# A change to a kernel

A Trainium2 kernel in raw Bass. Each change is traced through the code before it is run; then its result is given, and at the end why.

## The inputs

From the reference program:

~~~python
D_MODEL = 1024
BATCH = 1
SEQ = 256
DEPTH = 1
GDN_HEADS = 8
GDN_HEAD_DIM = 128
GDN_WIDTH = GDN_HEADS * GDN_HEAD_DIM
SSD_HEADS = 16
SSD_HEAD_DIM = 64
SSD_WIDTH = SSD_HEADS * SSD_HEAD_DIM
SSD_GROUPS = 2
SSD_STATE = 128
BC_WIDTH = SSD_GROUPS * SSD_STATE
MIX_WIDTH = GDN_WIDTH + SSD_WIDTH
CONV_K = 7
CHUNK = 64
N_EXPERTS = 16
EXPERT_FF = 512
EC_FACTOR = 2
EPS = 1e-6
DT_MIN = 1e-3
DT_MAX = 0.1
CONV_CH = 3 * GDN_WIDTH + SSD_WIDTH + 2 * BC_WIDTH
GATE_CH = GDN_WIDTH + SSD_WIDTH
SCALAR_CH = 4 * GDN_HEADS + 2 * SSD_HEADS
PROJ_OUT = CONV_CH + GATE_CH + SCALAR_CH
F32 = jnp.float32
DEPTH_2 = 2
BLOCK = 128
NEG = -1e30
MLA_HEADS = 8
MLA_Q_RANK = 256
MLA_KV_RANK = 128
MLA_NOPE = 64
MLA_ROPE = 32
MLA_V = 64
MLA_WIDTH = MLA_HEADS * MLA_V
ROPE_THETA = 10000.0
SWA_HEADS = 8
SWA_KV_HEADS = 2
SWA_GROUP = SWA_HEADS // SWA_KV_HEADS
SWA_HEAD_DIM = 64
SWA_WINDOW = 128
SWA_WIDTH = SWA_HEADS * SWA_HEAD_DIM
SWA_KV_WIDTH = SWA_KV_HEADS * SWA_HEAD_DIM
N_BRANCH = 3
def setup_inputs(seed=0):
    out = dict(first_inputs(seed))
    for name, value in second_inputs(seed + 1).items():
        if name != "x":
            out[name + "_2"] = value
    return out
def setup_inputs(seed=0):
    import zlib
    import numpy as np
    out = dict(_drawn_inputs(seed))
    spreads = {}
    factors = {'conv_b': 3.408,
     'gdn_norm_w': 4.728,
     'ssd_D': 5.606,
     'ssd_norm_w': 3.967,
     'norm2_w': 3.921,
     'b_ada_2': 2.773,
     'g_q_2': 8.0,
     'g_kv_2': 3.103,
     'sink_2': 28.578,
     'lam_k1_2': 8.0,
     'lam_k2_2': 19.842,
     'lam_q2_2': 2.817,
     'g_sub_2': 3.165}
    for name, (base, spread) in spreads.items():
        noise = np.random.default_rng([zlib.crc32(name.encode()), seed]).standard_normal(out[name].shape)
        drawn = base * np.exp(spread * noise) if base else spread * noise
        out[name] = __import__('jax').numpy.asarray(drawn.astype(out[name].dtype))
    for name, factor in factors.items():
        out[name] = (out[name] * factor).astype(out[name].dtype)
    return out
~~~

## The kernel

This version passes the check below. Parts that the changes do not touch are left out, as marked.

~~~python
import math
from contextlib import ExitStack
import concourse.bass as bass
from concourse import mybir
import numpy as np
P = 128
F32 = mybir.dt.float32
F32R = mybir.dt.float32r
ALU = mybir.AluOpType
ACT = mybir.ActivationFunctionType
AX_X = mybir.AxisListType.X
EPS = 1e-6
T = 256
TT = T // P
D = 1024
DK = D // P
GH, GD = 8, 128
# ... lines 18 to 20 left out
CONV_CH = 3 * GH * GD + SH * SP_ + 2 * SG * P
CT = CONV_CH // P
GATE_CH = GH * GD + SH * SP_
SCAL = 4 * GH + 2 * SH
NSC = 2 * GH + 2 * SH
NSB = NSC + 2 * GH
SQ = 32
QN = P // SQ
# ... lines 29 to 35 left out
HS, KVS, DS = 8, 2, 64
HD, DD = 4, 64
# ... lines 38 to 43 left out
BIAS_W = 3 * P
# ... lines 45 to 48 left out
COLW = 512
# ... lines 50 to 57 left out
MODS = 3 * DK
V_GSUB = V_BADA + L2 * MODS
V_C = V_GSUB + L2
class Steps:
    def __init__(self, sem, names):
        self.sem, self.names, self.n = sem, names.split(), 0
    def at(self, name, r=0):
        return r * len(self.names) + self.names.index(name) + 1
    def one(self, name):
        due = self.names[self.n % len(self.names)]
        assert due == name, (due, name)
        self.n += 1
        return 1
# ... lines 71 to 135 left out
def hybrid_kernel(nc, A, out, scratch):
# ... lines 137 to 142 left out
    with ctx:
        def sem(name):
            return ctx.enter_context(nc.semaphore(name))
# ... lines 146 to 151 left out
        bank = [ctx.enter_context(nc.psum_tensor(f"bank{i}", [P, 512], F32)) for i in range(8)]
# ... lines 153 to 160 left out
        xT, xT_r = twin("xT", DK, T)
        cols = sb("cols", 4 * P)
# ... lines 163 to 171 left out
        with ExitStack() as st:
# ... lines 173 to 195 left out
            ntmp = sb("ntmp", 2, 512, where=st)
# ... lines 197 to 199 left out
            with ExitStack() as s2:
                rows = sb("rows", 4, P, where=s2)
# ... lines 202 to 204 left out
            with ExitStack() as s2:
                gates = sb("gates", TT, GATE_CH, where=s2)
# ... lines 207 to 214 left out
            LT = ring[2][:].rearrange("p (h i n) -> p h i n", h=GH, i=4)
            qkd = ring[3][:].rearrange("p (h i n) -> p h i n", h=GH, i=4)
            nsq = [ring[3][:, i * 512:(i + 1) * 512] for i in range(8)]
            work4 = ring[RING - 1][:]
            E = [four(work4, 512 * i) for i in range(4)]
# ... lines 220 to 223 left out
            Yc, Xc = [free[:, i * 1024:(i + 1) * 1024].rearrange("p (h c d n) -> p h c d n", h=GH, c=TT, d=2) for i in range(2)]
# ... lines 225 to 238 left out
        bias = sb("bias", HS + HD, BIAS_W, where=post)
# ... lines 240 to 308 left out
        blocks, inverses = (nc.dram_tensor(n, (P, SQ * SQ), F32, kind="Internal").ap() for n in ("blocks", "inverses"))
        def block_rows(v, d, q):
            return bass.AP(tensor=v.tensor, offset=(d * 64 + q * 16) * SQ * SQ, ap=[[SQ, SQ], [SQ * SQ, GH * TT], [1, SQ]])
        load_x, load_eye, load_tri, load_rows, load_small = map(sem, ("load_x", "load_eye", "load_tri", "load_rows", "load_small"))
# ... lines 313 to 355 left out
        front_pe = Steps(sem("front_pe"), "cols x0 x1 x2 x3 scal cs rows")
        front_act = Steps(sem("front_act"), "rms n0 n1 n2 n3 n4 n5 n6 n7 beta lnd eg ed")
        front_dve = Steps(sem("front_dve"), "cols xn0 xn1 g gc done halves rows")
# ... lines 359 to 361 left out
        conv_in = Steps(sem("conv_in"), "copy")
# ... lines 363 to 366 left out
        gate_pe = Steps(sem("gate_pe"), "block")
        gate_act = Steps(sem("gate_act"), "block")
        norm_sq = Steps(sem("norm_sq"), "pair")
        norm_pe = Steps(sem("norm_pe"), "pair")
        norm_act = Steps(sem("norm_act"), "pair")
        norm_dve = Steps(sem("norm_dve"), "pair")
        nat_pe = Steps(sem("nat_pe"), "bank")
        nat_out = Steps(sem("nat_out"), "bank")
        NAT = [(vnat, VT0, t, q) for t in range(TT) for q in range(2)] \
            + [(xnat, XT0, t, q) for t in range(TT) for q in range(2)] \
            + [(bnat, BT0, 0, 0)] \
            + [(knat, KT0, t, q) for t in range(TT) for q in range(2)]
        kq_pe, e_act, lt_dve = Steps(sem("kq_pe"), "kq decay"), Steps(sem("e_act"), "E"), Steps(sem("lt_dve"), "LT qkd")
        blocks_out, blocks_in, inv_out, inv_in = map(sem, ("blocks_out", "blocks_in", "inv_out", "inv_in"))
        lt_pool = Steps(sem("lt_pool"), "diagonal")
        inv_dve = Steps(sem("inv_dve"), "V XY")
        gdn_pool = [Steps(sem(f"gdn_pool{s}"), "X Y") for s in range(2)]
        gdn_pe = [Steps(sem(f"gdn_pe{s}"), "P5 X5 Y5 P6 Y6 u S K2 Q2 u2 o") for s in range(2)]
# ... lines 385 to 391 left out
        ssdh_pe, ssdh_act = Steps(sem("ssdh_pe"), "cb"), Steps(sem("ssdh_act"), "cb")
# ... lines 393 to 399 stand in the diff
        mix_act = Steps(sem("mix_act"), "gdn ssd")
# ... lines 401 to 412 left out
        rt_act = Steps(sem("rt_act"), "n0 n1 n2 rms exp hi0 hi1 affT")
# ... lines 414 to 426 left out
        ln_act = Steps(sem("ln_act"), "n0 n1 n2 n3")
# ... lines 428 to 477 left out
        UNITS = 8
# ... lines 479 to 484 stand in the diff
            c = V_CW + j // V_CW_TILE * P + j % V_CW_TILE * CT + n
            return cols[:, c:c + 1]
        block = ctx.enter_context(nc.Block())
        @block.sync
        def _(sp):
            sp.dma_start(xres[:], A["x"][0].rearrange("(t p) d -> p t d", p=P)).then_inc(load_x, 16)
            sp.dma_start(eye[:], A["tri"][:, 0, :]).then_inc(load_eye, 16)
            for i, (name, at, lo, n) in enumerate(ROW_LOADS):
                sp.dma_start(rows[at % P:at % P + n, at // P, :], A[name + "_rows"][lo:lo + n, :]).then_inc(load_rows, 16)
            sp.dma_start(wscal[:], A["w_in"][0].rearrange("(k p) n -> p k n", p=P)[:, :, PROJ - SCAL:PROJ]
                         ).then_inc(load_small, 16)
            for dst, name in ((brow, "dtb"), (arow, "alog"), (drow, "ssd_D")):
                lo = 0
                for part in (A[name] if isinstance(A[name], list) else [A[name]]):
                    n = part.shape[-1]
                    sp.dma_start(dst[:, lo:lo + n], part.to_broadcast([P, n])).then_inc(load_small, 16)
                    lo += n
            for n, (name, _, _, nk, _, w) in enumerate(plan):
# ... lines 503 to 506 left out
                for i, src in enumerate(parts(plan[n])):
                    dst = ring[slot[n]][:, i * nk * w:(i + 1) * nk * w]
                    if not isinstance(plan[n][1], tuple):
                        dst = dst.rearrange("p (k n) -> p k n", k=nk)
                    sp.dma_start(dst, src).then_inc(landed[slot[n]], 16)
# ... lines 512 to 527 left out
        def _(pe):
            taken = [0]
            def take(name):
                n = taken[0]
                taken[0] += 1
                got, _, _, nk, _, w = plan[n]
                assert got == name, (got, name)
                nk *= len(parts(plan[n]))
                pe.wait_ge(landed[slot[n]], arrived(n))
                return ring[slot[n]][:, 0:nk * w].rearrange("p (k n) -> p k n", k=nk)
            pending = []
            def block_read():
                pending.append((used, 1))
# ... lines 541 to 558 left out
            def mm(o, lhsT, rhs, start=True, stop=True):
                return release(nc.tensor.matmul(o, lhsT, rhs, start=start, stop=stop))
# ... lines 561 to 570 left out
            last.then_inc(front_pe.sem, front_pe.one("cols"))
# ... lines 572 to 585 left out
            def conv_tiles(pair, w, j):
                b = pair % 4
                if pair >= 4:
                    pe.wait_ge(conv_in.sem, 2 * (pair - 4) + 2)
# ... lines 590 to 595 left out
            def norm_pair(i):
                pe.wait_ge(norm_sq.sem, i + 1)
                if i == 0:
                    pe.wait_ge(front_dve.sem, front_dve.at("rows"))
                    pe.wait_ge(front_act.sem, front_act.at("beta"))
                if i >= 4:
                    pe.wait_ge(norm_act.sem, i - 3)
                mm(bank[4 + i % 4][:, 0:T], TRI["ones"], nsq[i][:, 0:T])
                mm(bank[4 + i % 4][:, T:2 * T], TRI["ones"], nsq[i][:, T:2 * T]).then_inc(norm_pe.sem, 1)
            for n in range(CONV_CH // COLW):
# ... lines 606 to 616 left out
                if n == 3:
                    pe.wait_ge(front_dve.sem, front_dve.at("halves"))
                    for c in range(TT):
                        last = tr(bank[5][0:2 * NSC, c * P:(c + 1) * P], halves_r[:, c, :].bitcast(F32))
# ... lines 621 to 646 stand in the diff
                    kc = cT[:, KT0 + h, c * P:(c + 1) * P]
                    mm(bank[KQ[h % 4]][:, c * P:(c + 1) * P], kc, kc)
                    last = mm(bank[KQ[h % 4]][:, (2 + c) * P:(3 + c) * P], kc, cT[:, QT0 + h, c * P:(c + 1) * P])
                last.then_inc(kq_pe.sem, kq_pe.one("kq"))
                if h >= 4:
                    pe.wait_ge(e_act.sem, e_act.at("E", h - 4))
# ... lines 653 to 658 left out
            def nat_bank(i):
                dst, t0, t, q = NAT[i]
                b = i % 4
                if i == 0:
                    pe.wait_ge(conv_out.sem, CT)
                    pe.wait_ge(lt_dve.sem, lt_dve.at("qkd", 4))
                if i in (1, 2, 3):
                    pe.wait_ge(*((lt_dve.sem, lt_dve.at("qkd", 5)) if i == 1 else (e_act.sem, e_act.at("E", i + 2))))
                if i >= 4:
                    pe.wait_ge(nat_out.sem, i - 3)
                for j in range(4):
# ... lines 670 to 680 stand in the diff
            gate_block(2)
            for i in range(9, 13):
                nat_bank(i)
# ... lines 684 to 691 stand in the diff
            def ada_rows(n, r):
# ... lines 693 to 699 stand in the diff
                    pe.wait_ge(ada_act.sem, n)
                for k in range(DK):
                    j = k % 4
                    last = mm(bank[6][32 * j:32 * j + 32, :], ccol[:, k:k + 1].to_broadcast([P, 32]), w[:, k, :], k < 4, k >= 4)
                last.then_inc(ada_pe.sem, ada_pe.one("rows"))
# ... lines 705 to 715 stand in the diff
                for d in range(2):
                    b = bank[1 + u % 2 + 3 * d]
                    mm(b[:], eye_r[:, 0, :], nmask_r[:, d, :].unsqueeze(1).to_broadcast([P, 2 * TT, P]), True, False)
                    for j in range(2):
                        col = 2 * GH + d * SH + 2 * u + j
# ... lines 721 to 729 stand in the diff
                    pe.wait_ge(gdn_pool[s].sem, gdn_pool[s].at("Y", r))
                    if r:
                        pe.wait_ge(d_.sem, d_.at("o", r - 1))
# ... lines 733 to 740 stand in the diff
                    for i in range(4):
                        last = mm(q4(B_[s], i), Yf[s][:, i, :], G[s][:, i, :])
                    last.then_inc(p_.sem, p_.one("X5"))
# ... lines 744 to 751 stand in the diff
                    pe.wait_ge(a_.sem, a_.at("X5", r))
                    for i in range(4):
                        last = mm(q4(A_[s], i), LT[:, h, i, :], X[s][:, i, :])
                    last.then_inc(p_.sem, p_.one("P6"))
                for s in range(2):
                    p_, d_, a_ = gdn_pe[s], gdn_dve[s], gdn_act[s]
                    pe.wait_ge(d_.sem, d_.at("G6", r))
# ... lines 759 to 772 stand in the diff
                for s in range(2):
# ... lines 774 to 776 left out
                    for i, (c, d) in enumerate(FIRST):
                        last = mm(q4(A_[s], i), knat[:, c, h * GD:(h + 1) * GD], LT[:, h, i, :])
                    last.then_inc(p_.sem, p_.one("S"))
                for s in range(2):
# ... lines 781 to 783 left out
                    for i, (c, d) in enumerate(SECOND):
                        last = mm(q4(B_[s], i), cT[:, KT0 + h, c * P:(c + 1) * P], LT[:, h, 2 + i, :])
# ... lines 786 to 1006 left out
            def at(pair, *index):
                return [v[index] for v in pair]
# ... lines 1009 to 1146 left out
                            last.then_inc(tq_pe.sem, tq_pe.one("bank"))
# ... lines 1148 to 1220 left out
                        last.then_inc(ot_pe.sem, ot_pe.one("bank"))
# ... lines 1222 to 1238 left out
                        last.then_inc(ot_pe.sem, ot_pe.one("bank"))
# ... lines 1240 to 1265 left out
                        last.then_inc(yt_pe.sem, yt_pe.one("bank"))
# ... lines 1267 to 1285 left out
        def _(act):
            n_chain = [0]
            def link(ins):
                n_chain[0] += 1
                ins.then_inc(act_chain, 1)
                act.wait_ge(act_chain, n_chain[0])
            def f(o, i, fn, scale=1.0, bias=0.0, **kw):
                return nc.scalar.activation(o, i, fn, scale=scale, bias=bias, **kw)
# ... lines 1294 to 1301 left out
            act.wait_ge(front_dve.sem, front_dve.at("cols"))
# ... lines 1303 to 1307 left out
            f(ccol[:], cols[:, V_C:V_C + DK], ACT.Silu).then_inc(c_ready, 1)
# ... lines 1309 to 1313 left out
            link(f(arow[:], arow[:], ACT.Exp))
            link(f(sa[:], sz[:], ACT.Abs))
            link(f(sa[:], sa[:], ACT.Exp, scale=-1.0))
            f(sl[:], sa[:], ACT.Ln, bias=1.0).then_inc(front_sl, 1)
            def conv_silu(n):
# ... lines 1319 to 1322 left out
                f(cT[:, n, :], acc[:, n % 4, :], ACT.Silu).then_inc(conv_out.sem, 1)
# ... lines 1324 to 1337 stand in the diff
                    act.wait_ge(conv_pe.sem, n // 2 + 1)
# ... lines 1339 to 1341 left out
                f(raw[:, i, 3:3 + T], bank[n // 2 % 4][:, n % 2 * T:(n % 2 + 1) * T], ACT.Copy
                  ).then_inc(conv_in.sem, conv_in.one("copy"))
                act.wait_ge(conv_in.sem, n + 1)
                f(acc[:, i, :], raw[:, i, 0:T], ACT.Identity, scale=cols[:, V_CW + n:V_CW + n + 1],
                  bias=cols[:, V_CB + n:V_CB + n + 1]).then_inc(conv_tap0.sem, 1)
                if n == 2:
                    act.wait_ge(front_dve.sem, front_dve.at("gc"))
                    f(lnd[:], lnd[:], ACT.Ln).then_inc(front_act.sem, front_act.one("lnd"))
                    f(eg[:], gc[:], ACT.Exp).then_inc(front_act.sem, front_act.one("eg"))
                    f(ed[:], ed[:], ACT.Exp).then_inc(front_act.sem, front_act.one("ed"))
                if n >= 3:
# ... lines 1353 to 1366 stand in the diff
                if dst is bnat:
                    o, v = dst[:], bank[i % 4][:].rearrange("p (a n) -> p a n", a=2)
# ... lines 1369 to 1374 stand in the diff
                if h >= 4:
                    act.wait_ge(lt_dve.sem, lt_dve.at("qkd", h - 4))
                for c in range(TT):
                    for d in range(2):
                        i = 2 * c + d
                        last = f(E[h % 4][:, i, :], bank[DECAY[h % 4]][:, i * P:(i + 1) * P], ACT.Exp,
                                 bias=nbias[:, c, d * GH + h:d * GH + h + 1])
# ... lines 1382 to 1394 stand in the diff
                    h = 2 * r + s
                    act.wait_ge(gdn_dve[s].sem, gdn_dve[s].at("o", r))
                    for t in range(TT):
# ... lines 1398 to 1418 stand in the diff
                for s, h, p_, d_, a_, o_ in each():
                    act.wait_ge(d_.sem, d_.at("us", r))
                    f(U[s][:, 0:2, :], bank[6 + s][:, 0:2 * P].rearrange("p (i n) -> p i n", i=2), ACT.Copy
                      ).then_inc(a_.sem, a_.one("u"))
                for s, h, p_, d_, a_, o_ in each():
                    act.wait_ge(p_.sem, p_.at("S", r))
                    f(LT[:, h, 2:4, :], bank[3 * s][:, 0:2 * P].rearrange("p (i n) -> p i n", i=2), ACT.Copy
                      ).then_inc(a_.sem, a_.one("S"))
                for s, h, p_, d_, a_, o_ in each():
                    act.wait_ge(p_.sem, p_.at("Q2", r))
                    for i, (c, d) in enumerate(((1, 0), (0, 1))):
                        last = f(QS[s][:, c, :], bank[6 + s][:, i * P:(i + 1) * P], ACT.Copy,
                                 scale=eg[:, c, d * GH + h:d * GH + h + 1])
# ... lines 1432 to 1442 left out
            def state_copy(v):
                act.wait_ge(ssds_pe.sem, ssds_pe.at("h", v))
                f(hst[v % 2], bank[3][:], ACT.Copy).then_inc(ssds_act.sem, 1)
            ssd_exps(0)
            act.wait_ge(ssdh_pe.sem, 1)
            f(cbs.rearrange("p g n -> p (g n)"), bank[0][:], ACT.Copy).then_inc(ssdh_act.sem, ssdh_act.one("cb"))
# ... lines 1449 to 1453 left out
            f(r_, r_, ACT.Exp, scale=-0.5).then_inc(mix_act.sem, mix_act.one("gdn"))
            def mix_copy(i):
                act.wait_ge(mixT_pe.sem, i + 1)
                b = bank[i % 4 if i >= 4 else 0]
                if i < 4:
                    f(mixT[:, 2 * i:2 * i + 2, :], b[:].rearrange("p (a n) -> p a n", a=2), ACT.Copy,
                      scale=cols[:, V_GDN:V_GDN + 1]).then_inc(mixT_act.sem, 1)
# ... lines 1461 to 1476 left out
            f(r_, r_, ACT.Exp, scale=-0.5).then_inc(mix_act.sem, mix_act.one("ssd"))
# ... lines 1478 to 1501 left out
            f(small[:, 6:8], small[:, 6:8], ACT.Exp, scale=-0.5).then_inc(rt_act.sem, rt_act.one("rms"))
            act.wait_ge(rt_act.sem, rt_act.at("rms"))
            def high_part(t):
                f(xn2[:, t, :], xres[:, t, :], ACT.Copy, scale=small[:, 6 + t:7 + t])
                f(xn2_hi[:, t, :], xres[:, t, :], ACT.Copy, scale=small[:, 6 + t:7 + t]).then_inc(rt_act.sem, rt_act.one(f"hi{t}"))
# ... lines 1507 to 1513 left out
            f(affT[0:NE, :], bank[5][0:NE, 0:T], ACT.Copy).then_inc(rt_act.sem, rt_act.one("affT"))
            for k in range(DK):
                act.wait_ge(gat_pe.sem, k + 1)
                f(xsT[:, k, :], bank[4 + k % 4][:], ACT.Copy, scale=n2_rows[:, k:k + 1]).then_inc(gat_act.sem, 1)
            act.wait_ge(pre_dve.sem, pre_dve.at("lam"))
            f(lsum[:], lsum[:], ACT.Exp).then_inc(pre_act.sem, pre_act.one("lam"))
            def bias_out(h):
                act.wait_ge(pre_pe.sem, pre_pe.at(f"b{h}"))
                f(bias[:, h, :], bank[3 + 3 * (h % 2)][:, 0:BIAS_W], ACT.Copy).then_inc(pre_act.sem, pre_act.one(f"b{h}"))
            for gi in range(NE // EG):
# ... lines 1524 to 1529 left out
                f(hid[:, gi % 2, :], bank[0][:], ACT.Silu).then_inc(ex_act.sem, ex_act.one("silu"))
# ... lines 1531 to 1534 left out
                f(hidT[:, gi % 2, :], bank[2][:], ACT.Copy).then_inc(ex_act.sem, ex_act.one("hT"))
# ... lines 1536 to 1539 left out
                f(ysb[gi][:, 512:1024], bank[5][:], ACT.Copy).then_inc(ex_act.sem, ex_act.one("y1"))
# ... lines 1541 to 1559 left out
            def ln_copies(l, t):
                for i in range(2):
                    act.wait_ge(ln_pe.sem, ln_pe.at(f"x{2 * t + i}", l))
                    for j in range(4):
                        k = 4 * i + j
                        last = f(xT[:, k, t * P:(t + 1) * P], bank[2 * t + i][:, j * P:(j + 1) * P], ACT.Identity,
                                 scale=s_col[:, l, k:k + 1], bias=modc[:, l * MODS + k:l * MODS + k + 1])
# ... lines 1567 to 1579 left out
            for l in range(L2):
                for b in range(3):
# ... lines 1582 to 1602 left out
                    if b == 0:
# ... lines 1604 to 1616 left out
                        for i in range(8):
                            act.wait_ge(tq_pe.sem, 8 * l + i + 1)
                            dst = qmT if i < 4 else kmT
                            f(dst[0:QK_M, 2 * (i % 4):2 * (i % 4) + 2, :], bank[i % 2][0:QK_M, :].rearrange("p (a n) -> p a n", a=2),
                              ACT.Copy).then_inc(tq_act.sem, tq_act.one("bank"))
                        if n_b:
                            act.wait_ge(bo_dve.sem, 4 * n_b)
                        for t in range(TT):
                            act.wait_ge(gt_pe.sem, groups(n_b) + t + 1)
                            f(gs[:, t, 0:512], bank[2 + t][:], ACT.Tanh, scale=0.5).then_inc(gt_act.sem, gt_act.one("group"))
                    def token_extras(t):
                        r = 2 * n_b + t
                        if b == 1:
                            act.wait_ge(un_max.sem, 8 * n_b + 4 * t + 4)
                            f(smx[:, t, :], smx[:, t, :], ACT.Exp).then_inc(to_act.sem, to_act.one("t"))
# ... lines 1632 to 1638 left out
                    def heads_out(i):
# ... lines 1640 to 1644 left out
                        f(o, bank[4 + i][:].rearrange("p (a n) -> p a n", a=o.shape[1]), ACT.Copy,
                          scale=g_sub[:, l:l + 1] if b == 2 else 1.0).then_inc(ot_act.sem, ot_act.one("bank"))
                    def z_out():
                        for t in range(TT):
                            act.wait_ge(gt_pe.sem, groups(n_b) + t + 1)
                            f(z[b % 2][:, t, :], bank[6 + t][:], ACT.Silu).then_inc(gt_act.sem, gt_act.one("group"))
# ... lines 1651 to 1657 left out
                    for it in range(UNITS + 1):
                        if it < UNITS:
# ... lines 1660 to 1665 left out
                            for m in range(2):
                                src = bank[u % 2][:, m * T:(m + 1) * T] if b == 0 else prob[:, u % 2, m, :]
                                last = f(prob[:, u % 2, m, :], src, ACT.Exp, scale=SCALE_M if b == 0 else 1.0,
                                         bias=nmx[:, u % 2, m:m + 1], accum_out=ssum[:, t, 2 * i + m:2 * i + m + 1])
# ... lines 1670 to 1672 left out
                        if it >= 1:
# ... lines 1674 to 1678 left out
                            f(probT[:, u % 2, 0:w_], bank[2 + u % 2][:, 0:w_], ACT.Copy).then_inc(un_pT.sem, un_pT.one("unit"))
# ... lines 1680 to 1699 left out
                      ).then_inc(yt_act.sem, yt_act.one("bank"))
# ... lines 1701 to 1716 left out
        def _(dve):
            n_chain = [0]
            def link(ins):
                n_chain[0] += 1
                ins.then_inc(dve_chain, 1)
                dve.wait_ge(dve_chain, n_chain[0])
# ... lines 1723 to 1730 left out
            def inverse(v):
                link(nc.vector.reciprocal(v, v))
# ... lines 1733 to 1736 left out
            dve.wait_ge(front_pe.sem, front_pe.at("cols"))
            for i, n in enumerate(ROWS_IN):
                last = nc.vector.tensor_copy(cols[:, i * P:i * P + n], bank[7][:, i * P:i * P + n])
            last.then_inc(front_dve.sem, front_dve.one("cols"))
# ... lines 1741 to 1747 left out
            both = [P, TT, NSC]
            ts(sz[:, :, NSC:NSB], scal[:, :, 0:2 * GH], -1.0, None, ALU.mult)
            tt(sz[:, :, 0:NSC], scal[:, :, 2 * GH:SCAL], brow[:].unsqueeze(1).to_broadcast(both), ALU.add).then_inc(front_sz, 1)
# ... lines 1751 to 1774 left out
            nc.vector.tensor_copy(nmask_r[:].rearrange("p (c d) n -> p c (d n)", c=TT),
                                  tri[:, 4:6, :].rearrange("p d n -> p (d n)").unsqueeze(1).to_broadcast([P, TT, 2 * P])
                                  ).then_inc(masks_in, 1)
            def normed(i):
                dve.wait_ge(norm_act.sem, i + 1)
                v = cT[:, 2 * i:2 * i + 2, :]
                tt(v, v, nsq[i].rearrange("p (a n) -> p a n", a=2), ALU.mult).then_inc(norm_dve.sem, 1)
            for n in conv_mine(False):
                if n == 12:
                    dve.wait_ge(front_pe.sem, front_pe.at("rows"))
                    nc.vector.tensor_copy(gT_r[0:2 * NSC].rearrange("p c n -> p (c n)"), bank[5][0:2 * NSC, 0:T]
                                          ).then_inc(front_dve.sem, front_dve.one("rows"))
                dve.wait_ge(conv_tap0.sem, n + 1)
                for j in range(1, CONV_K):
                    ins = stt(out=acc[:, n % 4, :], in0=raw[:, n % 4, j:j + T], scalar=tap(n, j), in1=acc[:, n % 4, :],
                              op0=ALU.mult, op1=ALU.add)
# ... lines 1791 to 1798 stand in the diff
                kq = bank[KQ[h % 4]][:].rearrange("p (a c n) -> p a c n", a=2, c=TT)
                for a, dst in ((0, LT), (1, qkd)):
                    tt(cd(dst[:, h]), kq[:, a].unsqueeze(2).to_broadcast([P, TT, 2, P]), cd(E[h % 4]), ALU.mult
                       ).then_inc(lt_dve.sem, lt_dve.one(("LT", "qkd")[a]))
            def sub(v, off, *dims):
                return bass.AP(tensor=v.tensor, offset=v.offset + off, ap=[list(v.ap[0])] + [list(x) for x in dims])
            link(nc.vector.memset(V, 0.0))
            nc.vector.memset(sub(V, 0, [SQ + 1, SQ]), 1.0)
            dve.wait_ge(blocks_in, 32)
            link(nc.vector.tensor_copy(Uin[64:128, :].rearrange("p (a b) -> p a b", a=SQ),
                                       Uraw[64:128, :].rearrange("p (a b) -> p b a", a=SQ)))
            link(ts(sub(V, 1, [2 * SQ + 2, SQ // 2]), sub(Uin, 1, [2 * SQ + 2, SQ // 2]), -1.0, None, ALU.mult))
            for n in (2, 4, 8):
# ... lines 1812 to 1832 left out
                link(nc.vector.tensor_reduce(sub(V, n, [step, nb], [SQ, n], [1, n]), terms, AX_X, ALU.add, negate=True))
            n, m = SQ // 2, SQ // 4
            for c0, nk in ((0, m), (m, n)):
                cube = sub(prod, 0, [m * nk, n], [nk, m], [1, nk])
                link(tt(cube, sub(Uin, n, [SQ, n], [0, m], [1, nk]), sub(V, n * (SQ + 1) + c0, [0, n], [1, m], [SQ, nk]), ALU.mult))
                link(nc.vector.tensor_reduce(sub(T1, c0, [n, n], [1, m]), cube, AX_X, ALU.add))
            for r0, nk in ((0, n), (m, m)):
                cube = sub(prod, 0, [n * nk, m], [nk, n], [1, nk])
                link(tt(cube, sub(V, r0 * (SQ + 1), [SQ, m], [0, n], [1, nk]), sub(T1, r0 * n, [0, m], [1, n], [n, nk]), ALU.mult))
                last = nc.vector.tensor_reduce(sub(V, n + r0 * SQ, [SQ, m], [1, n]), cube, AX_X, ALU.add, negate=True)
                if r0 == 0:
                    link(last)
            last.then_inc(inv_dve.sem, inv_dve.one("V"))
            dve.wait_ge(inv_in, 16 * 2 * QN)
            for src, dst, d in ((Yc, Xc, 0), (Xc, Yc, 1)):
                last = nc.vector.transpose(dst[:, :, :, d, :].rearrange("p h c n -> p (h c) n"),
                                           src[:, :, :, d, :].rearrange("p h c n -> p (h c) n"))
            last.then_inc(inv_dve.sem, inv_dve.one("XY"))
            dve.wait_ge(gate_act.sem, 8)
            dve.wait_ge(nat_out.sem, 13)
            for r in range(GH // 2):
# ... lines 1854 to 1856 left out
                def masked(s, b):
# ... lines 1858 to 1877 stand in the diff
                        last = ts(LT[:, h, i, :], bank[6 + s][:, i * P:(i + 1) * P], bed[:, i, i * GH + h:i * GH + h + 1],
# ... lines 1879 to 1971 left out
            for i in range(CAP // 8):
                dst = work if i % 2 == 0 else affT
# ... lines 1974 to 2186 left out
                        ins.then_inc(os_dve.sem, os_dve.one("bank"))
# ... lines 2188 to 2252 left out
        def _(pool):
            n_chain = [0]
            def link(ins):
                n_chain[0] += 1
                ins.then_inc(pool_chain, 1)
                pool.wait_ge(pool_chain, n_chain[0])
            prod = late[0][:].rearrange("p (a n) -> p a n", a=2)
            for n in conv_mine(True):
                pool.wait_ge(conv_tap0.sem, n + 1)
                for j in range(1, CONV_K):
                    link(nc.gpsimd.tensor_scalar(prod[:, j % 2], raw[:, n % 4, j:j + T], tap(n, j), None, ALU.mult))
                    ins = nc.gpsimd.tensor_tensor(acc[:, n % 4, :], acc[:, n % 4, :], prod[:, j % 2], ALU.add)
                    if j < CONV_K - 1:
# ... lines 2266 to 2279 stand in the diff
            pool.wait_ge(inv_dve.sem, inv_dve.at("V"))
# ... lines 2281 to 2290 stand in the diff
                    h, p_, o_ = 2 * r + s, gdn_pe[s], gdn_pool[s]
                    for src, dst, step, read in ((Xc, Xf, "X", "P5"), (Yc, Yf, "Y", "Y5")):
                        if r:
                            pool.wait_ge(p_.sem, p_.at(read, r - 1))
                        nc.gpsimd.tensor_tensor(dst[s].rearrange("p i (q n) -> p i q n", q=QN),
                                                src[:, h].rearrange("p c d n -> p (c d) n").unsqueeze(2).to_broadcast([P, 4, QN, SQ]),
                                                own.rearrange("p (q n) -> p q n", q=QN).unsqueeze(1).to_broadcast([P, 4, QN, SQ]),
# ... lines 2298 to 2390 left out
~~~

## The check

Each version is built for the chip and then run in the instruction-level simulator with its race detector on. The run must end, and the outputs must be finite and agree with the reference within bounds. A version can fail by a data race, a semaphore race, a deadlock, NaN or inf, wrong values, a read of memory that it has not written, or a refusal by the build. The simulator fills memory that was never written with NaN and refuses most reads of bytes that still belong to an earlier tile.

## Change 1, to the kernel above

~~~diff
--- before.py
+++ after.py
@@ -393,7 +393,7 @@
         ssds_pe = Steps(sem("ssds_pe"), "h y")
         ssds_pool = Steps(sem("ssds_pool"), "xw")
         ssds_act = Steps(sem("ssds_act"), "h")
-        ada_pe = Steps(sem("ada_pe"), "rows cols")
+        ada_pe, ada_cols_pe = Steps(sem("ada_pe"), "rows"), Steps(sem("ada_cols_pe"), "cols")
         ada_act = Steps(sem("ada_act"), "rows")
         ada_dve = Steps(sem("ada_dve"), "cols")
         c_ready = sem("c_ready")
@@ -479,6 +479,7 @@
         stored = sem("stored")
         def cd(t):
             return t.rearrange("p (c d) n -> p c d n", c=TT)
+        ADA = [(2, 3, 4), (5, 6, 7), (8, 9, None), (10, 11, None)]
         def conv_mine(pool):
             return [n for n in range(CT) if (n % 4 == 3 and n < CT - 1) == pool]
         def tap(n, j):
@@ -621,26 +622,32 @@
                     last.then_inc(front_pe.sem, front_pe.one("rows"))
                 conv_tiles(2 * n + 1, w, 1)
                 block_read()
+            def gate_tile(n, t, w):
+                if n == 0:
+                    pe.wait_ge(*((norm_act.sem, 8) if t == 0 else (lt_dve.sem, lt_dve.at("qkd", 7))))
+                elif n == 1:
+                    pe.wait_ge(e_act.sem, e_act.at("E", 6 + t))
+                else:
+                    pe.wait_ge(gate_act.sem, 2 * (n - 2) + t + 1)
+                    if n == 2 and t == 0:
+                        pe.wait_ge(lt_dve.sem, lt_dve.at("qkd", 6))
+                for k in range(DK):
+                    last = mm(bank[4 + 2 * (n % 2) + t][:], xT[:, k, t * P:(t + 1) * P], w[:, k, :], k == 0, k == DK - 1)
+                last.then_inc(gate_pe.sem, 1)
             def gate_block(n):
                 w = take("w_in")
-                if n == 0:
-                    pe.wait_ge(norm_act.sem, 8)
                 for t in range(TT):
-                    if n > 1:
-                        pe.wait_ge(gate_act.sem, 2 * (n - 2) + t + 1)
-                    elif n == 0:
-                        pe.wait_ge(lt_dve.sem, lt_dve.at("qkd", 6 + t))
-                    else:
-                        pe.wait_ge(e_act.sem, e_act.at("E", 6 + t))
-                    for k in range(DK):
-                        last = mm(bank[4 + 2 * (n % 2) + t][:], xT[:, k, t * P:(t + 1) * P], w[:, k, :], k == 0, k == DK - 1)
-                    last.then_inc(gate_pe.sem, 1)
+                    gate_tile(n, t, w)
                 block_read()
             def kq_decay(h):
                 if h == 0:
-                    pe.wait_ge(conv_in.sem, CT)
+                    pe.wait_ge(conv_in.sem, CT - 2)
                     pe.wait_ge(norm_dve.sem, 8)
                     pe.wait_ge(masks_in, 1)
+                elif h == 1:
+                    pe.wait_ge(conv_in.sem, CT)
+                elif h == 2:
+                    pe.wait_ge(gate_act.sem, 1)
                 if h >= 4:
                     pe.wait_ge(lt_dve.sem, lt_dve.at("qkd", h - 4))
                 for c in range(TT):
@@ -670,11 +677,14 @@
                     k, tt = (t0 + 4 * q + j, t) if t0 != BT0 else (t0 + j % 2, j // 2)
                     last = tr(bank[b][:, j * P:(j + 1) * P], cT[:, k, tt * P:(tt + 1) * P])
                 last.then_inc(nat_pe.sem, 1)
+            first_gate = take("w_in")
+            gate_tile(0, 0, first_gate)
             for h in range(GH):
                 kq_decay(h)
             for i in range(4):
                 nat_bank(i)
-            gate_block(0)
+            gate_tile(0, 1, first_gate)
+            block_read()
             gate_block(1)
             for i in range(4, 9):
                 nat_bank(i)
@@ -684,8 +694,6 @@
             gate_block(3)
             pe.wait_ge(front_act.sem, front_act.at("ed"))
             pe.wait_ge(front_dve.sem, front_dve.at("done"))
-            pe.wait_ge(gate_act.sem, 8)
-            pe.wait_ge(nat_out.sem, 13)
             A_, B_, C_, D_ = [bank[0], bank[3]], [bank[1], bank[4]], [bank[2], bank[5]], [bank[6], bank[7]]
             def q4(b, i, n=1):
                 return b[:, i * P:(i + n) * P]
@@ -693,7 +701,9 @@
                 w = take("w_ada_2")
                 if n == 0:
                     pe.wait_ge(c_ready, 2)
-                if n % 3 == 0 and r:
+                if n == 0:
+                    pe.wait_ge(gate_act.sem, 7)
+                if r and n == ADA[r][0]:
                     for s in range(2):
                         pe.wait_ge(gdn_act[s].sem, gdn_act[s].at("Q2", r - 1))
                 if n:
@@ -705,11 +715,13 @@
                 block_read()
             def ada_cols(n):
                 pe.wait_ge(ada_act.sem, n + 1)
-                if n:
+                if n == 0:
+                    pe.wait_ge(gate_act.sem, 8)
+                else:
                     pe.wait_ge(ada_dve.sem, n)
                 for i in range(4):
                     last = mm(bank[7][:, i:i + 1], ntmp[:, n % 2, i * P:(i + 1) * P], one32[:])
-                last.then_inc(ada_pe.sem, ada_pe.one("cols"))
+                last.then_inc(ada_cols_pe.sem, ada_cols_pe.one("cols"))
             def ssd_args(u):
                 if u >= 2:
                     pe.wait_ge(ssd_exp.sem, u - 1)
@@ -721,9 +733,18 @@
                         last = mm(b[:, j * T:(j + 1) * T], hot_r[0:2 * NSC, col:col + 1].to_broadcast([2 * NSC, P]),
                                   gT_r[0:2 * NSC].rearrange("p c n -> p (c n)"), False, j == 1)
                 last.then_inc(ssd_arg_pe.sem, ssd_arg_pe.one("unit"))
+            for n in range(ADA[0][0]):
+                ada_rows(n, 0)
+                if n:
+                    ada_cols(n - 1)
+            pe.wait_ge(gate_act.sem, 8)
+            pe.wait_ge(nat_out.sem, 13)
             pe.wait_ge(lt_pool.sem, GH)
             for r in range(GH // 2):
-                ada_rows(3 * r, r)
+                n0, n1_, n2_ = ADA[r]
+                if r == 0:
+                    ada_cols(n0 - 1)
+                ada_rows(n0, r)
                 for s in range(2):
                     h = 2 * r + s
                     p_, d_, a_ = gdn_pe[s], gdn_dve[s], gdn_act[s]
@@ -733,8 +754,8 @@
                     for i in range(4):
                         last = mm(q4(A_[s], i), LT[:, h, i, :], Xf[s][:, i, :])
                     last.then_inc(p_.sem, p_.one("P5"))
-                ada_cols(3 * r)
-                ada_rows(3 * r + 1, r)
+                ada_cols(n0)
+                ada_rows(n1_, r)
                 for s in range(2):
                     p_, d_, a_ = gdn_pe[s], gdn_dve[s], gdn_act[s]
                     pe.wait_ge(d_.sem, d_.at("G5", r))
@@ -744,8 +765,9 @@
                     for i in range(4):
                         last = mm(q4(C_[s], i), G[s][:, i, :], Yf[s][:, i, :])
                     last.then_inc(p_.sem, p_.one("Y5"))
-                ada_cols(3 * r + 1)
-                ada_rows(3 * r + 2, r)
+                ada_cols(n1_)
+                if n2_:
+                    ada_rows(n2_, r)
                 for s in range(2):
                     h = 2 * r + s
                     p_, d_, a_ = gdn_pe[s], gdn_dve[s], gdn_act[s]
@@ -759,14 +781,15 @@
                     for i in range(4):
                         last = mm(q4(C_[s], i), G[s][:, i, :], Y[s][:, i, :])
                     last.then_inc(p_.sem, p_.one("Y6"))
-                ada_cols(3 * r + 2)
+                if n2_:
+                    ada_cols(n2_)
                 FIRST = [(0, 0), (1, 1)]
                 SECOND = [(1, 0), (0, 1)]
                 for s in range(2):
                     h = 2 * r + s
                     p_, d_, a_ = gdn_pe[s], gdn_dve[s], gdn_act[s]
                     pe.wait_ge(a_.sem, a_.at("Y6", r))
-                    pe.wait_ge(ada_dve.sem, 3 * r + 3)
+                    pe.wait_ge(ada_dve.sem, (n2_ or n1_) + 1)
                     for i, (c, d) in enumerate(FIRST):
                         last = mm(q4(D_[s], i), Y[s][:, 2 * c + d, :], vnat[:, c, h * GD:(h + 1) * GD])
                     last.then_inc(p_.sem, p_.one("u"))
@@ -1324,14 +1347,11 @@
             def squares(i):
                 act.wait_ge(conv_out.sem, 2 * i + 2)
                 f(nsq[i], cT[:, 2 * i:2 * i + 2, :].rearrange("p a n -> p (a n)"), ACT.Square).then_inc(norm_sq.sem, 1)
-            def inverse_norms(i0):
+            def norms(i0):
                 for i in range(i0, i0 + 4):
                     act.wait_ge(norm_pe.sem, i + 1)
                     n = GD if i < 4 else 1
-                    last = f(nsq[i], bank[4 + i % 4][:], ACT.Ln, scale=float(n), bias=EPS * n)
-                link(last)
-                for i in range(i0, i0 + 4):
-                    f(nsq[i], nsq[i], ACT.Exp, scale=-0.5).then_inc(norm_act.sem, 1)
+                    f(nsq[i], bank[4 + i % 4][:], ACT.Sqrt, scale=float(n), bias=EPS * n).then_inc(norm_act.sem, 1)
             act.wait_ge(margins, 1)
             for n in range(CT):
                 if n % 2 == 0:
@@ -1353,14 +1373,16 @@
                     conv_silu(n - 3)
                 if n >= 6 and n % 2 == 0 and n <= 20:
                     squares(n // 2 - 3)
-                if n in (18, 26):
-                    inverse_norms(n // 2 - 9)
+                if n in (18, 24):
+                    norms(0 if n == 18 else 4)
             for n in range(CT - 3, CT):
                 conv_silu(n)
+            def gate_tile_out(n, t):
+                act.wait_ge(gate_pe.sem, 2 * n + t + 1)
+                f(gates[:, t, n * COLW:(n + 1) * COLW], bank[4 + 2 * (n % 2) + t][:], ACT.Silu).then_inc(gate_act.sem, 1)
             def gate_out(n):
                 for t in range(TT):
-                    act.wait_ge(gate_pe.sem, 2 * n + t + 1)
-                    f(gates[:, t, n * COLW:(n + 1) * COLW], bank[4 + 2 * (n % 2) + t][:], ACT.Silu).then_inc(gate_act.sem, 1)
+                    gate_tile_out(n, t)
             def nat_copy(i):
                 dst, t0, t, q = NAT[i]
                 act.wait_ge(nat_pe.sem, i + 1)
@@ -1369,6 +1391,7 @@
                 else:
                     o, v = dst[:, t, q * 512:(q + 1) * 512], bank[i % 4][:]
                 f(o, v, ACT.Copy).then_inc(nat_out.sem, 1)
+            gate_tile_out(0, 0)
             act.wait_ge(front_dve.sem, front_dve.at("done"))
             for h in range(GH):
                 act.wait_ge(kq_pe.sem, kq_pe.at("decay", h))
@@ -1382,13 +1405,17 @@
                 last.then_inc(e_act.sem, e_act.one("E"))
             for i in range(4):
                 nat_copy(i)
-            gate_out(0)
+            gate_tile_out(0, 1)
             gate_out(1)
             for i in range(4, 9):
                 nat_copy(i)
             gate_out(2)
             for i in range(9, 13):
                 nat_copy(i)
+            act.wait_ge(inv_out, 16)
+            for q in range(QN):
+                act.dma_start(Xc[q * SQ:(q + 1) * SQ, :, :, 1, :].rearrange("p h c n -> p (h c) n"), block_rows(inverses, 1, q)
+                              ).then_inc(inv_in, 16)
             gate_out(3)
             def delta_squares(r):
                 for s in range(2):
@@ -1398,21 +1425,27 @@
                         last = f(cT[:, h, t * P:(t + 1) * P], onat[:, t, h * GD:(h + 1) * GD], ACT.Square,
                                  accum_out=small[:, 8 + t * GH + h:9 + t * GH + h])
                 return last
+            def rows_out(n):
+                act.wait_ge(ada_pe.sem, n + 1)
+                if n >= 2:
+                    act.wait_ge(ada_dve.sem, n - 1)
+                f(ntmp[:, n % 2, :], bank[6][:], ACT.Copy).then_inc(ada_act.sem, ada_act.one("rows"))
+            for n in range(ADA[0][0]):
+                rows_out(n)
             for r in range(GH // 2):
                 if r:
                     delta_squares(r - 1)
                 def each():
                     for s in range(2):
                         yield s, 2 * r + s, gdn_pe[s], gdn_dve[s], gdn_act[s], gdn_pool[s]
-                def rows_out(n):
-                    act.wait_ge(ada_pe.sem, ada_pe.at("rows", n))
-                    f(ntmp[:, n % 2, :], bank[6][:], ACT.Copy).then_inc(ada_act.sem, ada_act.one("rows"))
-                rows_out(3 * r)
-                rows_out(3 * r + 1)
+                n0, n1_, n2_ = ADA[r]
+                rows_out(n0)
+                rows_out(n1_)
                 for s, h, p_, d_, a_, o_ in each():
                     act.wait_ge(p_.sem, p_.at("X5", r))
                     f(X[s], bank[1 + 3 * s][:].rearrange("p (i n) -> p i n", i=4), ACT.Copy).then_inc(a_.sem, a_.one("X5"))
-                rows_out(3 * r + 2)
+                if n2_:
+                    rows_out(n2_)
                 for s, h, p_, d_, a_, o_ in each():
                     act.wait_ge(p_.sem, p_.at("Y6", r))
                     f(Y[s], bank[2 + 3 * s][:].rearrange("p (i n) -> p i n", i=4), ACT.Copy).then_inc(a_.sem, a_.one("Y6"))
@@ -1791,8 +1824,8 @@
                     if j < CONV_K - 1:
                         link(ins)
                 ins.then_inc(conv_dve.sem, 1)
-                if n in (24, 32):
-                    for i in range(n // 2 - 12, n // 2 - 8):
+                if n in (24, 29):
+                    for i in range(0 if n == 24 else 4, 4 if n == 24 else 8):
                         normed(i)
             for h in range(GH):
                 dve.wait_ge(e_act.sem, e_act.at("E", h))
@@ -1858,20 +1891,25 @@
                     return tt(G[s].rearrange("p (c d) n -> p c (d n)", c=TT), bank[3 * s][:].rearrange("p (c n) -> p c n", c=TT),
                               gmask[b].rearrange("p d n -> p (d n)").unsqueeze(1).to_broadcast([P, TT, 2 * P]), ALU.mult)
                 def ada_out(n):
-                    dve.wait_ge(ada_pe.sem, ada_pe.at("cols", n))
+                    dve.wait_ge(ada_cols_pe.sem, n + 1)
                     nc.vector.tensor_copy(modc[:, 4 * n:4 * n + 4], bank[7][:, 0:4]).then_inc(ada_dve.sem, ada_dve.one("cols"))
+                n0, n1_, n2_ = ADA[r]
+                if r == 0:
+                    for n in range(n0):
+                        ada_out(n)
                 for s, h, p_, d_, a_, o_ in each():
                     dve.wait_ge(p_.sem, p_.at("P5", r))
                     masked(s, 5).then_inc(d_.sem, d_.one("G5"))
-                ada_out(3 * r)
+                ada_out(n0)
                 for s, h, p_, d_, a_, o_ in each():
                     dve.wait_ge(p_.sem, p_.at("Y5", r))
                     nc.vector.tensor_copy(Y[s], bank[2 + 3 * s][:].rearrange("p (i n) -> p i n", i=4)).then_inc(d_.sem, d_.one("Y5"))
-                ada_out(3 * r + 1)
+                ada_out(n1_)
                 for s, h, p_, d_, a_, o_ in each():
                     dve.wait_ge(p_.sem, p_.at("P6", r))
                     masked(s, 6).then_inc(d_.sem, d_.one("G6"))
-                ada_out(3 * r + 2)
+                if n2_:
+                    ada_out(n2_)
                 for s, h, p_, d_, a_, o_ in each():
                     dve.wait_ge(p_.sem, p_.at("u", r))
                     for i in range(2):
@@ -2266,14 +2304,14 @@
                         link(ins)
                 ins.then_inc(conv_pool.sem, 1)
             pool.wait_ge(lt_dve.sem, lt_dve.at("LT", GH - 1))
-            for d in range(2):
-                for q in range(QN):
-                    pool.dma_start(block_rows(blocks, d, q),
-                                   LT[q * SQ:(q + 1) * SQ].rearrange("p h (c d) n -> p (h c) d n", c=TT)[:, :, d, q * SQ:(q + 1) * SQ]
-                                   ).then_inc(blocks_out, 16)
-            pool.wait_ge(blocks_out, 16 * 2 * QN)
+            for q in range(QN):
+                both = bass.AP(tensor=blocks.tensor, offset=q * 32 * SQ * SQ, ap=[[SQ, SQ], [SQ * SQ, 2 * GH * TT], [1, SQ]])
+                pool.dma_start(both, LT[q * SQ:(q + 1) * SQ].rearrange("p h i n -> p (h i) n")[:, :, q * SQ:(q + 1) * SQ]
+                               ).then_inc(blocks_out, 16)
+            pool.wait_ge(blocks_out, 16 * QN)
             for d, dst in ((0, Uin), (1, Uraw)):
-                pool.dma_start(dst[64 * d:64 * d + 64, :], blocks[64 * d:64 * d + 64, :]).then_inc(blocks_in, 16)
+                one = bass.AP(tensor=blocks.tensor, offset=d * SQ * SQ, ap=[[2 * SQ * SQ, 64], [1, SQ * SQ]])
+                pool.dma_start(dst[64 * d:64 * d + 64, :], one).then_inc(blocks_in, 16)
             for h in range(GH):
                 nc.gpsimd.affine_select(LT[:, h], LT[:, h], [[0, 4], [1, P]], ALU.not_equal, 1.0, base=0, channel_multiplier=-1
                                         ).then_inc(lt_pool.sem, lt_pool.one("diagonal"))
@@ -2281,10 +2319,9 @@
             pool.dma_start(inverses, V).then_inc(inv_out, 16)
             pool.wait_ge(inv_out, 16)
             pool.wait_ge(nat_out.sem, 8)
-            for d, dst in ((0, Yc), (1, Xc)):
-                for q in range(QN):
-                    pool.dma_start(dst[q * SQ:(q + 1) * SQ, :, :, d, :].rearrange("p h c n -> p (h c) n"), block_rows(inverses, d, q)
-                                   ).then_inc(inv_in, 16)
+            for q in range(QN):
+                pool.dma_start(Yc[q * SQ:(q + 1) * SQ, :, :, 0, :].rearrange("p h c n -> p (h c) n"), block_rows(inverses, 0, q)
+                               ).then_inc(inv_in, 16)
             pool.wait_ge(inv_dve.sem, inv_dve.at("XY"))
             for r in range(GH // 2):
                 for s in range(2):
~~~

### Trace

1. Diff, in order.
 - `ada_pe` is split into `ada_pe` ("rows") and `ada_cols_pe` ("cols").
 - `ADA` is a new table of ada blocks per round.
 - PE: `gate_block` becomes `gate_tile` plus a loop. Tile (0,0) in bank 4 moves before `kq_decay`, whose waits change (`conv_in` CT-2, CT, `gate_act` 1).
 - PE: the waits `gate_act` 8 and `nat_out` 13 move after two early `ada_rows`. Banks 6 and 7, `ntmp`, `ada_act` and `ada_dve` are involved.
 - PE rounds follow `ADA[r]`.
 - ACT: `inverse_norms` (Ln, link, Exp) becomes `norms` (one Sqrt into `nsq[i]`). The second call moves from n=26 to n=24.
 - ACT: the first gate tile is drained early. Four DMAs into `Xc` are issued on ACT. `rows_out` gains an `ada_dve` wait.
 - DVE: `normed` 4..7 moves from n=32 to n=29. `ada_out` follows `ADA`.
 - Pool: `blocks` is written by 4 DMAs in a new layout and read with step 2. The `Xc` loads leave Pool.

2. Gate and kq banks. The old waits give the bank map. Nat banks 0 and 1 wait `qkd` 4 and 5, and nat banks 2 and 3 wait `E` 4 and 5. Gate banks 4 and 5 waited `qkd` 6 and 7, and banks 6 and 7 waited `E` 6 and 7. That fits KQ = 0,1,4,5 and DECAY = 2,3,6,7, although the defining lines are left out.
 CT is (3072+1024+512)/128 = 36. Head 0 uses banks 0 and 2, whose last conv pairs are 16 and 14. `conv_in` 34 covers both. Pair 17 (bank 1) is covered by head 1's `conv_in` CT.
 Head 2 writes bank 4 after `gate_act` 1, the drain of tile (0,0). That tile waited `norm_act` 8, so ACT's norm reads of banks 4 to 7 are finished.
 Tile (0,1) waits `qkd` 7. Block 2, tile 0 in bank 4 waits both `gate_act` 1 and `qkd` 6; its second tile waits `gate_act` 2. These accesses are ordered.

3. Does the early gate tile deadlock? ACT issues `gate_tile_out(0, 0)` before its E loop, and PE issues tile (0,0) before kq. Count 1 arrives before head 2 needs it, and the take order is unchanged.

4. Norm timing. At n=24 ACT has issued 25 raw copies and waits up to `norm_pe` 8. PE conv pair p needs `conv_in` 2p-6, so pairs up to 15 can proceed. Squares(7) was issued at n=20 and needs `conv_out` 16. The placement of `norm_pair` on PE is left out, so the cycle question cannot be closed completely. DVE owns n=29 (29%4=1), so `normed(4..7)` does run.

5. Norm values. What does `nsq[i]` hold when it is consumed? Before the change, Ln then `ACT.Exp, scale=-0.5` gave (n·sum + EPS·n)^(-1/2), the inverse norm. Now the last write before it is consumed is
 `f(nsq[i], bank[4 + i % 4][:], ACT.Sqrt, scale=float(n), bias=EPS * n)`,
 which is the norm itself. The consumer is printed in full and is not in the diff:
 `tt(v, v, nsq[i].rearrange("p (a n) -> p a n", a=2), ALU.mult).then_inc(norm_dve.sem, 1)`.
 The DVE hunk changes only when `normed` is called. No reciprocal stands between: `normed` waits `norm_act` i+1, which the Sqrt itself raises. Therefore k becomes k·|k| instead of k/|k|, and q becomes q·sqrt(128)·|q|. Both are certain on every schedule.

6. Size of that error. For i=4 (first k pair), n=1 and |k'| = |k|². `kq_decay` forms k'·k' products that scale as |k|⁴, where the correct diagonal is 1. These enter LT, the 32-by-32 inverses, and the P5 to Y6 block products. A unit-lower-triangular inverse over 128 tokens multiplies such off-diagonal terms along long chains.
 If silu outputs have rms 0.35, |k|² is about 16 and |k'|² about 250. With overlap 0.1 and beta 0.5, the factor per token is about 12, and 12^127 is far beyond fp32 (3e38, passed near step 36). Inf then meets masks of zero and opposite-signed inf, giving NaN. With |k|² near 1 or below, the numbers would stay finite and merely be wrong. The input draw that fixes |k| is left out; a 128-channel head of ordinary activation scale is well above 1.

7. Ada chain. Bank 6 was last drained by gate tile (3,0), count 7, and bank 7 by count 8. The waits `gate_act` 7 and 8 match.
 First trips: rows 0, rows 1 (`ada_act` 1), cols 0 (`ada_act` 1), then cols 1 (`ada_act` 2, `ada_dve` 1), rows 2. DVE issues `ada_out(0)` and `ada_out(1)` before G5, which feeds cols 1 and `rows_out(3)` (`ada_dve` 2).
 `rows_out(4)` needs `ada_dve` 3, from `ada_out(2)` after G5. Its PE side follows Y5, so no cycle.
 Middle, r=1: rows 5, 6, 7; `rows_out(5)` needs `ada_dve` 4, and `rows_out(6)` needs 5, both reached in round 0.
 Last, r=3: rows 10, 11, with None skipped; u waits `ada_dve` 12. Twelve blocks of 4 fill 48 columns of `modc`. The wait n-1 protects `ntmp[:, n % 2]` from cols(n-2).

8. Blocks layout. The write places (h,i) of quarter q at row 32q+4h+2c+d. The read at 2j+d, with j = 16q+2h+c, puts it on partition 64d+j, the same place `block_rows` expects after inversion. Each write DMA is 32×32×32 on both sides; partitions come from dim 0. Only 4 increments of 16 occur, and the wait is 64.

9. `Xc` on ACT. ACT waits `inv_out` 16, so `inverses` has landed. Its nat copies have waited `nat_pe` up to 13, stronger than the old `nat_out` 8 as far as PE's reads go. `inv_in` receives 4 from ACT and 4 from Pool: 128, the full total DVE waits for. `inv_out` depends on Pool and DVE's V, neither of which needs gate block 3, so no cycle. The Trainium skill says to wait for the full DMA count, and that is kept.

10. Weighing. The synchronization changes close on the printed lines, apart from the left-out placement in step 4. The certain fault is step 5: a norm is multiplied in where its inverse is required. By step 6 the likely first symptom is overflow in the triangular inverse, becoming inf or NaN. Finite wrong values are the alternative if key norms are small. The forecast is NaN or inf.

Verdict before the run: it produces NaN or inf (chance of passing: 3 in 100).

### Result

The version produced NaN or inf.

~~~text
NonfiniteError: ring4 has 9 nonfinite elements, 0.0034332275390625%
~~~

## Trying a fix

Step 5 found it. The 9 nonfinite elements (0.0034332275390625%) in ring4, likely the slot `work4`, fit the overflow of step 6. `normed` has to receive the inverse; a linked `inverse(nsq[i])` on DVE supplies it and keeps the `ACT.Sqrt`.

~~~diff
--- before.py
+++ after.py
@@ -1811,4 +1811,5 @@
             def normed(i):
                 dve.wait_ge(norm_act.sem, i + 1)
+                inverse(nsq[i])
                 v = cT[:, 2 * i:2 * i + 2, :]
                 tt(v, v, nsq[i].rearrange("p (a n) -> p a n", a=2), ALU.mult).then_inc(norm_dve.sem, 1)
~~~

The reciprocal of sqrt(n·sum + EPS·n) is the factor that Ln and Exp gave, and EPS keeps it finite. `link` orders the reciprocal before the multiply through `dve_chain`, and `norm_act` orders it after the Sqrt; no other count moves. Left risks are the dtype of `nsq` in a reciprocal, a second fault hidden behind the overflow, and the left-out ring and norm-pair lines. The rest of the trace closes, so a pass is likely. Chance of passing: 85 in 100.

The patched version stopped with an error in the simulator.

~~~text
RuntimeError: Attempt to update semaphore #145 inv_in but it's being used by a software dma
~~~

### A second try, on top of the first

The nonfinite elements of ring4 no longer show: the first try cured that fault, and another one that it hid now stops the run. The message says that semaphore #145, `inv_in`, may not be updated because a software DMA uses it. The change left the four `Yc` loads on Pool, whose DMAs are software generated, and moved the four `Xc` loads to `act.dma_start`, which is hardware generated; both still end in `.then_inc(inv_in, 16)`. Step 9 added up the 128 but not who raises it. The moved ACT lines set it off. A repair has to give each kind its own semaphore and make DVE wait for 16 * QN on each. Moving the loads back to Pool would undo the change. `inv_out` and the `blocks` semaphores are raised by Pool alone.

~~~diff
--- before.py
+++ after.py
@@ -379,4 +379,5 @@
         kq_pe, e_act, lt_dve = Steps(sem("kq_pe"), "kq decay"), Steps(sem("e_act"), "E"), Steps(sem("lt_dve"), "LT qkd")
         blocks_out, blocks_in, inv_out, inv_in = map(sem, ("blocks_out", "blocks_in", "inv_out", "inv_in"))
+        inv_in_act = sem("inv_in_act")
         lt_pool = Steps(sem("lt_pool"), "diagonal")
         inv_dve = Steps(sem("inv_dve"), "V XY")
@@ -1416,5 +1417,5 @@
             for q in range(QN):
                 act.dma_start(Xc[q * SQ:(q + 1) * SQ, :, :, 1, :].rearrange("p h c n -> p (h c) n"), block_rows(inverses, 1, q)
-                              ).then_inc(inv_in, 16)
+                              ).then_inc(inv_in_act, 16)
             gate_out(3)
             def delta_squares(r):
@@ -1878,5 +1879,6 @@
                     link(last)
             last.then_inc(inv_dve.sem, inv_dve.one("V"))
-            dve.wait_ge(inv_in, 16 * 2 * QN)
+            dve.wait_ge(inv_in, 16 * QN)
+            dve.wait_ge(inv_in_act, 16 * QN)
             for src, dst, d in ((Yc, Xc, 0), (Xc, Yc, 1)):
                 last = nc.vector.transpose(dst[:, :, :, d, :].rearrange("p h c n -> p (h c) n"),
~~~

Each semaphore now has one kind of DMA behind it, and each receives 4 increments of 16, the 64 that DVE waits for before the transposes of `Yc` and `Xc`. No engine waits for anything new, so no cycle arises. The cost is one more semaphore. The risks are a left-out reader of `inv_in` and a further fault in the later stages, the early ada blocks included, which the run may not have reached. Chance of passing: 85 in 100.

The patched version passed the check.

The pass confirms the reciprocal and the split semaphore together; the second message had already shown the ring4 error gone. The patched version was not run on a chip. The patch cures both faults and gives up nothing of the change; DVE waits for the same eight loads. The second cause says "but not who raises it"; step 9 does name 4 from ACT and 4 from Pool. The slot `work4` was a guess at left-out lines.

## Why change 1 failed

The rule comes from the code: the scaling in `normed` multiplies, so `nsq[i]` must hold the inverse norm. Before the change, Ln followed by `ACT.Exp, scale=-0.5` supplied it. The wrong scaling is plain arithmetic on every schedule, so a chip would be harmed too; its exact output is not run.

The second rule comes from the simulator: a semaphore in use by a software DMA refuses an update from another kind of issuer. Before the change all eight loads of `Yc` and `Xc` were issued by Pool, so `inv_in` had one kind of DMA behind it. By the Trainium skill's page on DMA, Pool's DMAs are software generated and ACT's are hardware generated. The run shows the refusal, not what a chip would do with the shared semaphore.

The trace in hindsight. Step 5 decided the first fault, and it holds. Step 6 chose overflow over finite wrong values using guessed inputs (rms 0.35, overlap 0.1, beta 0.5). The result settles that doubt in favour of nonfinite values but confirms neither the guesses nor the chain of 36 steps. The products P5 to Y6 come after the loads that raise `inv_in`, and the first run stopped without the refusal of that semaphore, so it most likely ended before them. The nonfinite values then arose in or before the 32-by-32 inverses, where no chain over 128 tokens exists yet. Step 9 named both issuers of `inv_in` and counted 128 rightly, but did not ask whether Pool and ACT may share one semaphore, so step 10 closed the synchronization too early. Steps 2 and 4 left the bank map and the placement of `norm_pair` resting on left-out lines; the patched version passed with both as they were.

To carry over. When an activation that produced an inverse (Ln then Exp with scale -0.5) is replaced by Sqrt, check that the consumer gains a reciprocal; if it still multiplies without one, follow the growth into any triangular inverse downstream. When part of a group of DMAs moves from Pool to ACT or SP, check who raises the semaphore as well as its total, and give each kind its own.
